# A change to a kernel

A Trainium2 kernel in Tile. Each change is traced through the code before it is run; then its result is given, and at the end why.

## The inputs

From the reference program:

~~~python
D_MODEL = 1024
BATCH = 1
SEQ = 2048
DEPTH = 1
CHUNK = 64
POOL_WIDTH = D_MODEL // 2
POOL_GROUPS = 4
POOL_GROUP_DIM = POOL_WIDTH // POOL_GROUPS
POOL_WINDOWS = (2, 4, 8, 16)
CONV_WIDTH = D_MODEL // 2
CONV_K = 31
D_FF = 4 * D_MODEL
IN_COLS = POOL_WIDTH + 2 * CONV_WIDTH + 2 * D_MODEL
EPS = 1e-6
kernel_name = "hybrid_pool_conformer_conv_gated_block"
_drawn_inputs = setup_inputs
def setup_inputs(seed: int = 0) -> dict:
    key = jax.random.key(seed)
    ks = jax.random.split(key, 20)
    L, D = DEPTH, D_MODEL
    nrm = lambda k, shape, fan_in: jax.random.normal(k, shape, jnp.float32) * (fan_in ** -0.5)
    gain = lambda k, shape: 1.0 + 0.05 * jax.random.normal(k, shape, jnp.float32)
    return {
        "x": jax.random.normal(ks[0], (BATCH, SEQ, D), jnp.float32),
        "norm_mix_pre": gain(ks[1], (L, D)),
        "w_in": nrm(ks[2], (L, D, IN_COLS), D),
        "pool_w": nrm(ks[3], (L, POOL_GROUPS, POOL_GROUP_DIM, POOL_GROUP_DIM), POOL_GROUP_DIM),
        "pool_scale": gain(ks[4], (L, POOL_WIDTH)),
        "w_pool_out": nrm(ks[5], (L, POOL_WIDTH, D), POOL_WIDTH),
        "conv_w": nrm(ks[6], (L, CONV_K, CONV_WIDTH), CONV_K),
        "conv_b": 0.02 * jax.random.normal(ks[7], (L, CONV_WIDTH), jnp.float32),
        "conv_ln_g": gain(ks[8], (L, CONV_WIDTH)),
        "conv_ln_b": 0.02 * jax.random.normal(ks[9], (L, CONV_WIDTH), jnp.float32),
        "w_conv_out": nrm(ks[10], (L, CONV_WIDTH, D), CONV_WIDTH),
        "w_o": nrm(ks[11], (L, D, D), D),
        "norm_mix_post": gain(ks[12], (L, D)),
        "norm_mlp_pre": gain(ks[13], (L, D)),
        "w_up": nrm(ks[14], (L, D, D_FF), D),
        "w_down": nrm(ks[15], (L, D_FF, D), D_FF),
        "norm_mlp_post": gain(ks[16], (L, D)),
    }
def setup_inputs(seed=0):
    import zlib
    import numpy as np
    out = dict(_drawn_inputs(seed))
    spreads = {}
    factors = {'conv_b': 3.583, 'conv_ln_b': 6.818}
    for name, (base, spread) in spreads.items():
        noise = np.random.default_rng([zlib.crc32(name.encode()), seed]).standard_normal(out[name].shape)
        drawn = base * np.exp(spread * noise) if base else spread * noise
        out[name] = __import__('jax').numpy.asarray(drawn.astype(out[name].dtype))
    for name, factor in factors.items():
        out[name] = (out[name] * factor).astype(out[name].dtype)
    return out
~~~

## The kernel

This version passes the check below. Parts that the changes do not touch are left out, as marked.

~~~python
from contextlib import ExitStack, contextmanager, nullcontext
import concourse.bass as bass
import concourse.tile as tile
from concourse import mybir
from concourse._compat import with_exitstack
from concourse.masks import make_identity
F32 = mybir.dt.float32
F32R = mybir.dt.float32r
I32 = mybir.dt.int32
AF = mybir.ActivationFunctionType
ALU = mybir.AluOpType
NOSYNC = mybir.DependencyInfo(mybir.DependencyClass.NoSync, mybir.DependencyReason.SCHED_ONLY)
P = 128
D = 1024
SEQ = 2048
T = 512
TB = 1024
NB = SEQ // TB
DC = D // P
CPS = DC // 2
# ... lines 21 to 29 left out
URGENT = 1500
# ... lines 31 to 37 left out
C_POST = 24
C_MPRE = 32
# ... lines 40 to 49 left out
def f32(ap):
    return ap.bitcast(F32)
@with_exitstack
def block_kernel(
    ctx: ExitStack,
    tc: tile.TileContext,
    xt: bass.AP,
# ... lines 57 to 60 left out
    w_o: bass.AP,
# ... lines 62 to 65 left out
):
    nc = tc.nc
    def pool(name, bufs, stack=ctx, **kw):
# ... lines 69 to 71 left out
    p_dram = pool("dram", 1, space=bass.MemoryType.DRAM)
    p_sm = pool("psm", 2)
    p_wr = pool("pwr", 4)
    p_ws = pool("pws", 2)
# ... lines 76 to 80 left out
    def nm(s):
        seq[0] += 1
        return f"{s}_{seq[0]}"
    def mk(pl, tag, dt=F32, shape=(P, TB)):
        return pl.tile(list(shape), dt, tag=tag, name=nm(tag))
    def dram(tag, shape=(P, TB), dt=F32):
        return p_dram.tile(list(shape), dt, tag=nm(tag), name=nm(tag))
    def two(ap):
        return ap.rearrange("p (c t) -> p c t", c=2)
    def per_token(ap):
        return ap.unsqueeze(1).to_broadcast([P, 2, T])
    def add(o, a, b):
        return nc.vector.tensor_tensor(o, a, b, op=ALU.add)
    def sub(o, a, b):
        return nc.vector.tensor_tensor(o, a, b, op=ALU.subtract)
    def mul(o, a, b):
        return nc.vector.tensor_tensor(o, a, b, op=ALU.mult)
    def load(o, src):
# ... lines 99 to 104 stand in the diff
    def mark(i):
        marks[i.ins.engine] = i.ins
        return i
    def ordered(i):
        to = marks.get(mybir.EngineType.PE)
        if to is not None:
            tc.add_manual_dep(i.ins, to.name, NOSYNC, reason="main line")
        return i
    class InOrder:
        def __init__(self, *engines):
            self.engines, self.last = engines, {}
            self.skip()
        def skip(self):
# ... lines 118 to 126 left out
    def behind():
        traced = nc.cur_bb.bb.instructions
        last, at = traced[-1], dict(marks)
        yield
        start = next(k for k in reversed(range(len(traced))) if traced[k] is last) + 1
        for i in traced[start:]:
            to = at.get(i.engine, at.get(mybir.EngineType.PE))
            if to is not None:
                tc.add_manual_dep(i, to.name, NOSYNC, reason="background")
# ... lines 136 to 139 left out
    inv_d = p_const.tile([P, 1], F32, tag="invd", name="inv_d")
    nc.gpsimd.memset(inv_d, 1.0 / D)
    inv_c = p_const.tile([P, 1], F32, tag="invc", name="inv_c")
    nc.gpsimd.memset(inv_c, 1.0 / CW)
    vd = [dram("vd", (P, TAPS - 1 + SEQ)) for _ in range(CC)]
    ud = [dram("ud", (P, HALO + SEQ)) for _ in range(CC)]
    def clear_halos():
        zero = mk(p_ws, "ws")[:, : TAPS - 1]
        nc.gpsimd.memset(zero, 0.0)
        for c in range(CC):
            aside(vd[c][:, : TAPS - 1], zero)
            aside(ud[c][:, :HALO], zero[:, :HALO])
    sad, sbd, mad, x1d = (
        {(b, c, t): dram(tag) for b in range(NB) for c in range(CPS) for t in (0, 1)}
        for tag in ("sad", "sbd", "mad", "x1d")
    )
    yd, zd, mxd = (
        {(b, c, p): dram(tag, dt=dt) for b in range(NB) for c in range(CC) for p in parts}
        for tag, dt, parts in (("yd", F32, (0,)), ("zd", F32, (0,)), ("mxd", F32, (0,)))
# ... lines 159 to 162 left out
    def split(src, pl, tag):
        hi = mk(pl, tag, F32R)
        lo = mk(pl, tag, F32R)
        nc.scalar.copy(hi, src)
        sub(lo, src, f32(hi))
        return hi, lo
    def split_w(src, n=TB, low=None, home=None):
        hi = mk(*(home or (p_wh, "wh")), F32R)
        lo = mk(*(home or (p_wl, "wl")), F32R)
        nc.scalar.copy(hi[:, :n], src[:, :n])
        if low is None:
            sub(lo[:, :n], src[:, :n], f32(hi[:, :n]))
        else:
            load(f32(lo), low)
        return hi, lo
    ahead = [AHEAD]
    def load_w(src, key):
        with tc.high_priority(offset=ahead[0]):
            raw = mk(p_wr, "wr")
            load(raw, src)
            known = kept.get((key, "low"))
            w = split_w(raw) if known is None else None
            if key is None:
                return w
        if w is None:
            with tc.high_priority(offset=260):
                w = split_w(raw, low=known)
        if known is None:
            kept[key, "low"] = dram("kept")
            later.append((kept[key, "low"], f32(w[1])))
        return w
    kept, later, due = {}, [], []
    def flush():
        while due:
            load(*due.pop())
        due.extend(later)
        later.clear()
# ... lines 200 to 203 left out
    def matmuls(ps, w, at, rhs, start=True, stop=True, main=True):
        order = passes(len(rhs))
        for n, (wp, k, xp) in enumerate(order):
            i = nc.tensor.matmul(
                ps,
                w[wp][:, (at + k) * P : (at + k + 1) * P],
                rhs[k][xp],
                start=start and n == 0,
                stop=stop and n == len(order) - 1,
                skip_group_check=True,
            )
            if main and n == 0:
                ordered(i)
        return i
    def psum(lab):
        return ps_mm.tile([P, TB], F32, tag="mm", name=nm(lab))
    def cell_rhs(cells):
        return [
            tuple(part[:, c * T : (c + 1) * T] for part in cell) for cell in cells for c in (0, 1)
        ]
    def product(ps, w, cells, start=True, stop=True):
        rhs = cell_rhs(cells)
        i = [matmuls(half_of(ps, q), w, 4 * q, rhs, start, stop) for q in (0, 1)]
        mark(i[1])
# ... lines 228 to 233 left out
    def weight_parts(src, key, b, keep, raw):
        s = {}
        def get(q):
            if q not in raw:
                raw[q] = mk(p_wr, "wr")
                load(raw[q], src[q])
            return raw[q]
        def minus(a, b, op=sub):
            o = mk(p_ws, "ws")
            op(o, a, b)
            return o
        def source(i):
            if i in (1, 2, 4):
                return get({1: 0, 2: 1, 4: 3}[i])
            if (key, i, "sum") in kept and b:
                if ("s", i) not in raw:
                    raw["s", i] = mk(p_wr, "wr")
                    load(raw["s", i], kept[key, i, "sum"])
                return raw["s", i]
            if i == 7:
                return minus(get(0), get(2))
            if i in (5, 6) and 1 not in s:
                s[1] = minus(get(2), get(3), add)
            if i == 6:
                s[2] = minus(s[1], get(0))
                return s[2]
            if i == 5:
                return s[1]
            return minus(get(1), s[2])
# ... lines 263 to 286 left out
    def token_parts(ops, raw, pl, tag, tmp, order=(1, 2, 5, 6, 3, 7, 4)):
# ... lines 288 to 305 left out
        of = {
            1: lambda j: raw(*B[0][j]),
            2: lambda j: raw(*B[2][j]),
            5: first,
            6: second,
            8: lambda j: raw(*B[1][j]),
# ... lines 312 to 317 left out
    class Parts:
        def __init__(self, gen):
            self.ops = {}
            self.gen = gen(self.ops)
        def step(self):
            next(self.gen, None)
        def some(self, raw, n):
            self.raw = raw
            for _ in range(n):
                self.step()
        def need(self, i):
            while len(self.ops.get(i, ())) < 2:
                next(self.gen)
            return self.ops[i]
    class Octet:
        def __init__(self, src, u, b, parts, sink, lab, keep=None, raw=None):
# ... lines 334 to 375 left out
    class Plain:
# ... lines 377 to 380 left out
        def get(self, q):
            self.raw[q] = mk(p_wr, "wr")
            load(self.raw[q], self.src[q])
# ... lines 384 to 386 left out
        def weight(self, m, t, k):
            q = 2 * m + k
            low = kept.get((self.key, (1, 2, "21", 4)[q], "low")) if t else None
# ... lines 390 to 449 left out
    def run_octets(octets, bg, left=None, soon=3):
# ... lines 451 to 458 left out
    G = T // P
    def small(tag, n, dt=F32):
        return mk(p_sm, tag, dt, (P, 2 * G))[:, :n]
    def root_acc(st, ss, inv_n, at=0, start=None, stop=True):
# ... lines 463 to 480 left out
    def root_pe(*ss, inv_n):
        st = root_psum()
        for t, s in enumerate(ss):
            root_acc(st, s, inv_n, t * G)
        return st[:, : len(ss) * G]
    def root_dve(st, q=None):
        n = st.shape[1]
        def sm(tag, dt=F32):
            return small(tag, n, dt)
        a = sm("sa")
        if q is None:
            nc.vector.tensor_scalar(a, st, EPS, None, op0=ALU.add)
        else:
            t = sm("s1")
            mul(t, st, q)
            t2 = sm("s2")
            mul(t2, t, q)
            nc.vector.tensor_scalar(a, t2, SQ**-2, EPS, op0=ALU.mult, op1=ALU.add)
        y = sm("sy", I32)
        nc.vector.tensor_scalar(y, a.bitcast(I32), -0.5, MAGIC, op0=ALU.mult, op1=ALU.add)
        y = f32(y)
        def step(op, x, c, z, tag, o=ALU.mult):
            r = sm(tag)
            nc.vector.scalar_tensor_tensor(r, x, c, z, op0=op, op1=o)
            return r
        h = sm("s1")
        mul(h, y, y)
        h2 = sm("s2")
        mul(h2, h, a)
        h = step(ALU.add, h2, -10.0 / 3.0, h2, "s1")
        y = step(ALU.add, h, 5.0, y, "sy")
        h = sm("s1")
        mul(h, y, y)
        h = step(ALU.mult, h, -0.5 * 0.375**3, a, "s2")
        y = step(ALU.add, h, 1.5 * 0.375, y, "sy")
        if q is not None:
            y2 = sm("sy")
            mul(y2, y, q)
            y = y2
        return y
    def root_short(a, scale):
# ... lines 522 to 524 left out
        def step(op, x, c, z, tag, o=ALU.mult):
            r = sm(tag)
            nc.vector.scalar_tensor_tensor(r, x, c, z, op0=op, op1=o)
            return r
# ... lines 529 to 557 left out
    def spread_whole(y):
        rb = mk(ps_rb, "rb", F32, (P, T))
# ... lines 560 to 565 left out
    def spread_pe(dg, w=None, order=False):
        rb = mk(ps_rb, "rb", F32, (P, T))
# ... lines 568 to 584 left out
        with tc.high_priority(offset=URGENT):
            return spread_pe(spread_dve(root_dve(st), tmp))
    def spread_steps(y, tmp, lag, got):
        halves = range(y.shape[1] // G)
        dgs = [spread_dve(y[:, t * G : (t + 1) * G], tmp) for t in halves]
        yield lag
        for t in halves:
            got(t, spread_pe(dgs[t]))
    def inv_rms_steps(ss, inv_n, tmp, lag, got):
        st = root_pe(*ss, inv_n=inv_n)
        yield lag
        yield from spread_steps(root_dve(st), tmp, lag, got)
    class Squares:
        def __init__(self, tmp):
            self.tmp, self.ss = tmp, None
        def add(self, src, scale=1.0, own=False):
            sq = src if own else mk(*self.tmp)
            nc.scalar.activation(sq, src, AF.Square, scale=scale)
            if self.ss is None:
                self.ss = sq
            else:
                add(self.ss, self.ss, sq)
        def total(self):
            o = self.ss[:, :T]
            add(o, o, self.ss[:, T:])
            return o
    def none():
# ... lines 612 to 614 left out
    early = ExitStack()
# ... lines 616 to 619 left out
    BIG, TR = (p_big, "big"), (p_tr, "tr")
    W = HALO + TB
    def tr(dt=F32):
        return mk(*TR, dt)
    nc.scalar.activation(small("s1", G), f32(ones)[:, :G], AF.Sigmoid)
    whole = tr()[:, :P]
# ... lines 626 to 630 left out
    def gained(dst, src, gain, c):
        for i in (0, 1):
            s = slice(i * T, (i + 1) * T)
            nc.scalar.activation(dst[:, s], src[:, s], AF.Copy, scale=col(gain + 2 * c + i))
    def lazily(make):
        kept = {}
        def get(c, t):
            if (c, t) not in kept:
                kept[c, t] = make(c, t)
            return kept[c, t]
        return get
# ... lines 642 to 648 left out
        with tc.high_priority(offset=URGENT):
# ... lines 650 to 659 left out
    class FirstNorm:
        def __init__(self, t, r):
            self.t, self.r = t, r[:, t * T : (t + 1) * T]
        def squares(self):
            sq = Squares(TR)
# ... lines 665 to 678 left out
        def spread(self):
            rb = spread_pe(self.dg, order=True)
# ... lines 681 to 708 left out
    def in_stats(b):
        r = mk(p_ss, "r", F32, (P, W))[:, :TB]
        for t in (0, 1):
            sq = Squares(TR)
# ... lines 713 to 718 left out
            ss = sq.total()
            yield 3
            def got(_, rb):
                nc.scalar.copy(r[:, t * T : (t + 1) * T], rb)
            yield from inv_rms_steps([ss], inv_d, TR, 4, got)
        r_in[b] = r
    def input_parts(b, ops):
        x = load_x(b, {})
        r = r_in[b]
        def make(c, t):
            gained(x[c, t], x[c, t], C_PRE, c)
            mul(two(x[c, t]), two(x[c, t]), per_token(r[:, t * T : (t + 1) * T]))
            return x[c, t]
# ... lines 732 to 738 left out
    def glu(b, parts):
        def one(u):
            sg = {}
# ... lines 742 to 779 left out
        def get(c):
            v = window(TAPS - 1 + TB)
            load(v, vd[c][:, b * TB : b * TB + TAPS - 1 + TB])
            return v
# ... lines 784 to 811 left out
    def norm_steps(b, lag):
# ... lines 813 to 822 left out
        for t in (0, 1):
            s = slice(t * T, (t + 1) * T)
            rb = mk(ps_rb, "rb", F32, (P, T))
            nc.tensor.matmul(rb, ones, sh[:, s], start=True, stop=False)
            nc.tensor.matmul(rb, ones, sl[:, s], start=False, stop=True)
            nc.scalar.activation(mu[:, s], rb, AF.Copy, scale=1.0 / CW)
        yield 1
        ss = mk(p_ss, "sm")
        for c in range(CC):
            if c + 2 < CC:
                prefetch(c + 2)
            sub(y[c], y[c], mu)
            load(yd[b, c, 0], y[c])
            sq = ss if c == 0 else tr()
            nc.scalar.activation(sq, y[c], AF.Square)
            if c % 2:
                yield 1
            if c:
                add(ss, ss, sq)
        yield lag
        r = mk(p_ss, "r", F32, (P, W))[:, :TB]
        halves = [ss[:, t * T : (t + 1) * T] for t in (0, 1)]
        def got(t, rb):
            nc.scalar.copy(r[:, t * T : (t + 1) * T], rb)
        yield from inv_rms_steps(halves, inv_c, TR, lag, got)
        prefetch(0)
        yield 1
        sg = {}
        for c in range(CC + 1):
            if c < CC:
                if c + 1 < CC:
                    prefetch(c + 1)
                mul(y[c], y[c], r)
                sg[c] = tr()
                nc.scalar.activation(
                    sg[c], y[c], AF.Sigmoid, scale=col(C_LG + c), bias=col(C_LB + c)
# ... lines 859 to 862 left out
            if c:
                mul(y[c - 1], y[c - 1], sg[c - 1])
# ... lines 865 to 867 left out
    def pool_weight():
        raw = mk(p_wr, "wr")[:, :CW]
        load(raw, w_pool)
        nc.scalar.copy(pw[0], raw)
        sub(pw[1], raw, f32(pw[0]))
    def pool_steps(b, alone):
        def get(g):
            s, u = window(W), tr()
            load(s, ud[g][:, b * TB : b * TB + W])
            load(u, ud[g][:, HALO + b * TB : HALO + b * TB + TB])
            return s, u
        s, u = get(0)
        yield 1
        for g in range(CC):
            w, m = WINDOWS[g], 1
            while m < w:
                lo = HALO - (w - 2 * m)
                s2 = window(W) if alone or m in (2, 8) else mk(p_ss, "r", F32, (P, W))
                add(s2[:, lo:], s[:, lo:], s[:, lo - m : W - m])
                s, m = s2, 2 * m
                yield
            if b == 0:
                mul(
# ... lines 891 to 900 left out
            hl = split(u, *TR)
# ... lines 902 to 904 left out
            ps = psum("mix")
# ... lines 906 to 908 left out
            o = tr()
            nc.scalar.activation(o, ps, AF.Copy, scale=col(C_PSC + g))
            yield
            load(mxd[b, g, 0], o)
            yield
    def cell_of(d, homes):
        hi, lo = (mk(*home, F32R) for home in homes)
        load(f32(lo), d)
        return hi, lo
    def parted(hi, lo):
        nc.scalar.copy(hi, f32(lo))
        sub(lo, f32(lo), f32(hi))
        return hi, lo
    def fetch(d, b):
        with tc.high_priority(offset=60):
            cells = [cell_of(d[b, c, 0], (BIG, BIG)) for c in range(CC)]
            return [parted(*c) for c in cells]
    def fetch_spread(d, b):
        homes = [BIG] * CC + [(p_ws, "ws")] * 2 + [TR] * 2
        cells = [cell_of(d[b, c, 0], (homes[c], homes[CC + c])) for c in range(CC)]
        return [parted(*c) for c in cells]
    def half(cells, t):
        return [tuple(p[:, t * T : (t + 1) * T] for p in hl) for hl in cells]
    def ahead_by_one(keys, fetch_one, n=1):
        coming = []
        for i, k in enumerate(keys):
            while len(coming) <= n and i + len(coming) < len(keys):
                coming.append(fetch_one(keys[i + len(coming)]))
            yield k, coming.pop(0)
    def branch_a(b, mixed, bg):
        def gate_of(k):
            sg = tr()
            with tc.high_priority(offset=150) if b else nullcontext():
                load(sg, sad[(b, *k)])
            return sg
        keys = [(c, t) for c in range(CPS) for t in (0, 1)]
        for (c, t), sg in ahead_by_one(keys, gate_of, 2):
            if t == 0:
                w = load_w(w_po[c], ("po", c))
            ps = psum("A")
            for q in (0, 1):
                i = matmuls(ps[:, q * T : (q + 1) * T], w, CC * q, half(mixed, t))
            mark(i)
            flush()
            with tc.high_priority(offset=URGENT):
                mark(mul(sg, ps, sg))
            load(mad[b, c, t], sg)
            bg()
    def merge(b, bg, made=none):
# ... lines 958 to 967 stand in the diff
            if t == 0:
                w = load_w(w_co[c], ("co", c))
            ps = psum("B")
            for q in (0, 1):
# ... lines 972 to 1043 stand in the diff
        raw = lambda c, t: cells[c, t]
        t1, t2 = {}, {}
        def minus(a, b, home=TR):
            o = mk(*home)
            sub(o, a, b)
            return o
        def part(i, j, x):
            ops.setdefault(i, []).append(split(x, *BIG))
        J = (0, 1)
        for j in J:
            part(1, j, raw(j, 0))
            yield
        for j in J:
            t1[j] = minus(raw(j, 1), raw(j, 0), BIG)
        yield
        for j in J:
            part(2, j, raw(2 + j, 0))
            yield
        for j in J:
            t2[j] = minus(raw(2 + j, 1), t1[j], BIG)
            part(6, j, t2[j])
            yield
        for j in J:
            part(7, j, minus(raw(2 + j, 1), raw(j, 1)))
            yield
        for j in J:
            part(4, j, minus(raw(2 + j, 0), t2[j]))
            yield
        for j in J:
            part(5, j, t1[j])
            yield
# ... lines 1075 to 1117 stand in the diff
        def hold(key, p):
            held[key] = tr()
            mark(nc.scalar.copy(held[key], p))
        def sink(c, t, p, s):
            o[c, t] = mk(*BIG)
            if s is not None:
                with tc.high_priority(offset=300):
                    mark(add(o[c, t], p, s))
                p = o[c, t]
            sq[t].add(p)
            gained(o[c, t], p, C_POST, c)
        def fetch_x(t):
            for c in range(CPS):
                x[c, t] = mk(*BIG)
                load(x[c, t], xt[b, c, t])
        def roots(t):
            def got(_, rb):
                rbs[t] = rb
            with tc.high_priority(offset=URGENT):
                st = root_pe(sq[t].total(), inv_n=inv_d)
                g = spread_steps(root_dve(st), None, 1, got)
                next(g)
            yield 1
            drain(g)
        chain = None
        STEPS, MADE = {(1, 4): 1, (0, 5): 2}, ((0, 3), (1, 3))
        for n, (u, i) in enumerate(WO):
            w, ops = weight[u](i), cells.need(i)
            cells.need(WO[min(n + 3, len(WO) - 1)][1])
            k = (u, {1: "x", 2: "z", 6: "x", 7: "x", 4: "x", 5: "y", 3: "y"}[i])
            if i in (1, 2, 5):
                ps[k] = psum("wo")
            p = ps[k]
            product(p, w, ops, start=i in (1, 2, 5), stop=i in (2, 4, 3))
            flush()
            if i in (1, 6, 7):
                hold((u, i), p)
            elif i == 2:
                sink(u, 0, p, held[u, 1])
            elif i == 4:
                sink(u + 2, 0, p, None)
            elif i == 5:
                sink(u + 2, 1, p, held[u, 7])
            else:
# ... lines 1162 to 1169 stand in the diff
                fetch_x(1)
            with behind():
                for _ in range(STEPS.get((u, i), 0)):
# ... lines 1173 to 1178 stand in the diff
        for t in (0, 1):
            sq = Squares(buf)
            for c in range(0, CPS, 2):
                x = [mk(*buf) for _ in (0, 1)]
                for i in (0, 1):
                    load(x[i], x1d[b, c + i, t])
                yield 2
                sq.add(x[0], own=True)
                sq.add(x[1], own=True)
            yield 1
            ss = sq.total()
            yield 3
            if st is None:
                st = root_psum()
            root_acc(st, ss, inv_d, t * G)
        yield 1
        if b:
# ... lines 1196 to 1199 left out
            mul(f, f, f)
        r = root_dve(st[:, : 2 * G])
        q = p_const.tile([P, 2 * G], F32, tag=f"q{b}", name=f"q{b}")
        mul(q, r, r)
# ... lines 1204 to 1206 left out
    def mlp_up(b, parts):
        def one(u):
            f, other = {}, {}
            late = (b and u >= 2) or u >= 4
            def fetch_other():
# ... lines 1212 to 1215 left out
                ):
                    other[k] = fo()
                    load(other[k], fd[at])
            def sink(m, t, ps, s):
                o = tr()
                if s is not None:
                    mark(add(o, ps, s))
                    ps = o
                mark(nc.scalar.activation(o, ps, AF.Relu))
                nc.scalar.activation(o, o, AF.Square)
                f[m, t] = o
                def keep(i, cell, how=load):
                    fd[b, u, i] = dram("fd")
# ... lines 1229 to 1231 left out
                if b and (m, t) == (0, 0):
                    for k, d in other.items():
                        if k == "T4":
                            sub(d, d, other["T2"])
                        else:
                            sub(d, o, d)
                        keep(k, d, aside)
                if len(f) == 3 and (1, 0) not in f:
                    d = tr()
                    sub(d, f[1, 1], f[0, 1])
                    keep("t3", d)
                    if late:
                        sub(f[0, 1], f[0, 1], f[0, 0])
                        keep("t1", f[0, 1])
                    if late:
                        e = f["e"] = tr()
                        add(e, d, f[0, 0])
                        keep("t2", e)
                if late and (m, t) == (1, 0):
                    h = tr()
                    sub(h, o, f["e"])
# ... lines 1253 to 1259 left out
    class Lane:
        def __init__(self, rate, *gens):
            self.rate, self.gens, self.credit, self.wait = rate, list(gens), 0, 0
        def __call__(self):
# ... lines 1264 to 1267 left out
            while self.credit >= 1 and self.gens:
                self.credit -= 1
                n = next(self.gens[0], 0)
# ... lines 1271 to 1275 left out
        def empty(self):
            with behind():
                for g in self.gens:
                    drain(g)
            self.gens = []
    lanes = []
    def bg():
        with behind():
            for lane in lanes:
                lane()
    def drain(gen):
        for _ in gen:
            pass
    def empty():
        for lane in lanes:
            lane.empty()
        lanes.clear()
    def run(*octets, **left):
        run_octets([o for group in octets for o in group], bg, **left)
    ahead[0] = 45
    cells0 = lazily(first_cell)
    parts = Parts(lambda ops: first_parts(ops, cells0))
# ... lines 1298 to 1302 left out
    def opening():
        act = InOrder(mybir.EngineType.Activation)
        idle(20, root_psum())
        with tc.high_priority(offset=URGENT):
            halves = o1.by_halves(0, 0, 0)
            parts.step()
            next(halves)
            parts.need(("u", 0))
            drain(halves)
# ... lines 1312 to 1317 left out
        o1.run((0, 0, 0), None, none)
        o1.run((0, 0, 1), None, none)
        with tc.high_priority(offset=URGENT):
# ... lines 1321 to 1326 left out
        o1.run((1, 0, 0), None, none)
        idle(IDLE[2], root_psum(), marks[mybir.EngineType.PE])
        with tc.high_priority(offset=URGENT):
# ... lines 1330 to 1336 left out
        o1.run((1, 0, 1), None, none)
        with tc.high_priority(offset=URGENT):
# ... lines 1339 to 1345 left out
        o2.run(1, None, none)
        with tc.high_priority(offset=URGENT):
# ... lines 1348 to 1351 left out
        o2.run(2, None, none)
        dve.skip()
        with tc.high_priority(offset=URGENT):
# ... lines 1355 to 1358 left out
    with behind():
# ... lines 1360 to 1362 left out
    def then(f, o, at=4):
# ... lines 1364 to 1370 left out
    def after_glu():
        ahead[0] = AHEAD
        lanes.append(tail)
    def more():
        pool_weight()
        tail.gens.append(chain_of(pool_steps(0, True), conv_steps(0, (1, 2, 3), False)))
        tail.rate = 3
    pi = pool_in(0, parts)[0]
    run_first(o1, then(lambda: lanes.append(stats), then(after_glu, o2, 6)), bg, dve)
# ... lines 1380 to 1387 left out
    mixed = fetch(mxd, 0)
    parts = Parts(lambda ops: input_parts(1, ops))
    lanes.clear()
    branch_a(0, mixed, parts.step)
# ... lines 1392 to 1402 left out
    def pooling():
        lanes[0].rate = 2.8
        lanes.append(Lane(1.7, pool_steps(1, False)))
        lanes.append(Lane(1.5, behind_all(conv_steps(1, (0, 1, 2, 3)), "conv", ("windows", 1))))
    pi = pool_in(1, parts)[0]
    g1 = glu(1, parts), gate(1, parts, 3, sad, "ga", "lows")
    run(
        [then(pooling, then(parting, pi, 5))],
        g1[0],
        g1[1],
        gate(1, parts, 5, sbd, "gb", "sums"),
    )
    conv1 = lanes.pop()
# ... lines 1416 to 1427 stand in the diff
    n = [0]
    def step():
        n[0] += 1
        if n[0] <= 3:
            with behind():
                next(chain, None)
        else:
            parts.step()
    parts.need(2)
    branch_a(1, mixed, step)
    conv1.rate = 1.2
    conv1.gens.append(norm_steps(1, 2))
    lanes.append(conv1)
    level = {}
    def level_weights(part, n, home, third=None):
        def get(s, o, home):
            t = home()
            (load if part == 1 else aside)(t, w_down[2 * s + o, part - 1])
            return t
        def kept_as(k, t):
            level[part, k, n] = dram("level")
            aside(level[part, k, n], t)
        a21, a22 = get(n, 1, home), get(n + 2, 1, home)
        yield 1
        a11 = get(n, 0, third or home)
# ... lines 1453 to 1457 left out
        sub(a21, a11, a21)
        kept_as(7, a21)
        yield
        sub(a11, a22, a11)
        kept_as(6, a11)
        a12 = get(n + 2, 0, home)
        yield part
        sub(a12, a12, a11)
# ... lines 1466 to 1470 left out
    lanes.append(Lane(1, when_idle(level_weights(2, 0, window, lambda: mk(p_y, "y")), 42)))
# ... lines 1472 to 1477 left out
    early.close()
    p_fo = pool("pfo", 6)
    def fo(dt=F32):
        return mk(p_fo, "fo", dt)
    LAST = SLABS - 1
    SHARED, ALONE = (5, 6, 3, 7), (4,)
    FO = (p_fo, "fo")
# ... lines 1485 to 1488 left out
    def weight_down(i, s, o, home=None):
        def get(q):
            t = mk(p_wr, "wr")
            load(t, w_down[2 * s + o, q] if isinstance(q, int) else wsum[s, o])
            return t
        def joined(op, p, q):
            t = mk(p_ws, "ws")
            op(t, get(p), get(q))
            if i in (5, 6):
                wsum[s, o] = dram("wsum")
                load(wsum[s, o], t)
            return t
        with tc.high_priority(offset=AHEAD):
            if i == 5:
                return split_w(joined(add, 2, 3))
            if i == 6:
                return split_w(joined(sub, "sum", 0))
            if i == 3:
                return split_w(joined(sub, 1, "sum"))
            if i == 7:
                return split_w(joined(sub, 0, 2))
            return split_w(get({1: 0, 2: 1, 4: 3}[i]), home=home)
    def token_cells(s, i, b, home=TR, hi_home=BIG):
# ... lines 1512 to 1521 left out
        with tc.high_priority(offset=AHEAD):
            cells = []
            for j in (0, 1):
                u = 2 * s + j
                lo = mk(*home, F32R)
                t = f32(lo)
                load(t, fd[b, u, a])
                if m is not None:
                    t2 = mk(*home)
                    load(t2, fd[b, u, m])
                    (add if i == 6 else sub)(t2, t, t2)
                    t = t2
                    if i == 6:
                        t4 = mk(*FO)
                        load(t4, fd[b, u, (1, 0)])
                        sub(t4, t4, t)
                        fd[b, u, "t4"] = dram("fd")
                        aside(fd[b, u, "t4"], t4)
                hi = mk(*hi_home, F32R)
                nc.scalar.copy(hi, t)
                sub(lo, t, f32(hi))
                cells.append((hi, lo))
        return cells
    acc = {}
    def down_product(s, i, b, w, cells):
        first = s == 0 or (s, i, b) == (1, *FILL[1:])
        for o in (0, 1):
            if first and i in SHARED and o and b:
                acc[o, b] = (root_psum(), root_psum())
            elif first:
                acc[o, b] = psum("down")
# ... lines 1553 to 1555 left out
            bg()
    c00, c01, c11, u = {}, {}, {}, {}
    def last_product(i, o, b, ps):
        k = o, b
        def taken(c):
            c[k] = mk(*BIG)
            for h, p in spans(ps):
                mark(nc.scalar.copy(c[k][:, h], p))
# ... lines 1564 to 1582 left out
    class Finish:
# ... lines 1584 to 1594 left out
        def steps(self, lag, sooner=0, behind_total=3):
            sq = Squares(FO)
# ... lines 1597 to 1602 left out
            with tc.high_priority(offset=sooner):
                ss = sq.total()
# ... lines 1605 to 1618 left out
        def first_squares(self):
            sq = Squares(FO)
# ... lines 1621 to 1630 left out
    def at_end(f, w, cells):
# ... lines 1632 to 1634 left out
        ps = psum("down")
        first = psum("rb")
        rbs = {}
        line = InOrder(
            mybir.EngineType.PE, mybir.EngineType.DVE, mybir.EngineType.Activation
        )
        line.last[mybir.EngineType.PE] = marks[mybir.EngineType.PE]
# ... lines 1642 to 1651 left out
        def joined(h):
            of = ps[:, h * T : (h + 1) * T].rearrange("p (c t) -> p c t", c=2)
            add(at(y, h), at(y, h), of)
        def squared(h):
            sq = mk(*FO)[:, :T].rearrange("p (c t) -> p c t", c=2)
# ... lines 1657 to 1689 left out
        with tc.high_priority(offset=URGENT):
# ... lines 1691 to 1693 left out
            sq = squared(0)
# ... lines 1695 to 1712 left out
            sq = squared(1)
            sums(1, [sq[:, 0], sq[:, 1]], st, False, True)
            idle(IDLE[1], first[:, :T])
            rbs[1] = spread_whole(root(st))
            for n in f.order[:2]:
# ... lines 1718 to 1720 left out
                load(two(out[f.b, n, f.t])[:, :, HT:], x)
            scaled = {}
            for k, n in enumerate(f.order[2:]):
                scaled[n] = ps[:, k * T : (k + 1) * T].rearrange("p (c t) -> p c t", c=2)
                mul(
                    scaled[n], at(f.ready[n], 1),
                    rbs[1][:, :HT].unsqueeze(1).to_broadcast([P, 2, HT]),
# ... lines 1728 to 1731 left out
            load(two(out[f.b, n, f.t])[:, :, HT:], x)
            for i, queue in enumerate((store, load)):
                x = at(f.x[c], 1)[:, i]
                add(x, x, scaled[c][:, i])
                queue(two(out[f.b, c, f.t])[:, i, HT:], x)
# ... lines 1737 to 1744 left out
    def fill_cells():
        fill["cells"] = token_cells(*FILL, FO, FO)
    def filler():
        s, i, b = FILL
        cells = fill.pop("cells")
        for o in (0, 1):
            w = weight_down(i, s, o)
            ps = psum("down")
            product(ps, w, cells)
            t = tr()
            mark(nc.scalar.copy(t, ps))
            fill[o, b] = dram("acc")
            store(fill[o, b], t)
            bg()
    LEVEL = ORDER
    def level_weight(part, p, n):
        with tc.high_priority(offset=AHEAD):
            t = mk(p_wr, "wr")
            o = {1: 2 * n, 2: 2 * (n + 2), 4: 2 * (n + 2) + 1}.get(p)
            load(t, level[part, p, n] if o is None else w_down[o, part - 1])
            return split_w(t)
    def level_cell(part, p, u):
        cell, T = {1: ((0, 0), "T"), 2: ((1, 0), "V")}[part]
        b, at, k = {
            1: (0, 0, cell), 2: (0, SLABS, cell), 3: (1, SLABS, cell),
            5: (1, 0, T + "1"), 6: (1, SLABS, T + "2"), 7: (1, SLABS, T + "3"),
            4: (1, SLABS, T + "4"),
        }[p]
        return fd[b, u + at, k]
    def level_loads(part, p, homes, units=range(SLABS)):
        with tc.high_priority(offset=AHEAD):
            los = [mk(*homes, F32R) for _ in units]
# ... lines 1777 to 1779 left out
    def level_cells():
        def get(u, which):
            b, v = {22: (1, u + SLABS), 12: (1, u), 11: (0, u), 21: (0, u + SLABS)}[which]
            t = mk(*(BIG if u % 2 else FO))
            aside(t, fd[b, v, (1, 0)])
            return t
        def kept_as(k, v, t):
            fd[1, v, k] = dram("fd")
            aside(fd[1, v, k], t)
# ... lines 1789 to 1793 left out
        for u in range(SLABS):
            there = {}
            for k in NEED:
                if u + 1 < SLABS:
                    there[k] = get(u + 1, k)
                if k == 22:
                    t = mk(*(BIG if u % 2 else FO))
                    sub(t, here[22], here[12])
                    kept_as("V3", u + SLABS, t)
                elif k == 12:
                    sub(here[12], here[12], here[11])
                    kept_as("V1", u, here[12])
                elif k == 11:
                    sub(here[22], here[22], here[12])
                    kept_as("V2", u + SLABS, here[22])
                else:
                    sub(here[21], here[21], here[22])
# ... lines 1811 to 1813 left out
    def level_parts(los, sooner=AHEAD):
        with tc.high_priority(offset=sooner):
            return [parted(mk(*BIG, F32R), lo) for lo in los]
    sums_of, taken_of = {}, {}
    def level_product(p, w, cells):
        a = {1: "x", 2: "z", 6: "x", 7: "x", 4: "x", 5: "y", 3: "y"}[p]
        if p in (1, 2, 5):
            sums_of[a] = psum("down")
        ps = sums_of[a]
        for n in (0, 1):
# ... lines 1824 to 1827 left out
            if n == 0:
                bg()
        with tc.high_priority(offset=AHEAD):
            if p in (1, 5, 6, 4):
                o = taken_of[p] = mk(*BIG)
                mark(nc.scalar.copy(o, ps))
                if p == 4:
                    c00[1, 0] = o
            else:
                of, k = {2: (1, (0, 0)), 7: (5, (1, 1)), 3: (6, (0, 1))}[p]
                c00[k] = taken_of[of]
                mark(add(c00[k], ps, c00[k]))
        bg()
    def level_half(p, n, w, cells):
        a = {1: "x", 2: "z", 6: "x", 7: "x", 4: "x", 5: "y", 3: "y"}[p]
        if p in (1, 2, 5) and n == 0:
            sums_of[a] = psum("down")
        ps = sums_of[a]
        product(
            ps, w, cells, start=p in (1, 2, 5) and n == 0, stop=p in (2, 4, 3) and n == 1
        )
        if n:
            k = {1: (0, 0), 2: (0, 0), 6: (0, 1), 3: (0, 1), 5: (1, 1), 7: (1, 1), 4: (1, 0)}[p]
            with tc.high_priority(offset=AHEAD):
                mark(add(c00[k], c00[k], ps))
# ... lines 1853 to 1867 stand in the diff
    then(lambda: lanes.extend([Lane(1, chain_of(level_weights(1, 0, fo), level_weights(1, 1, fo), scales()))]), octs[1], 1)
    got = []
    then(lambda: got.append(level_loads(1, LEVEL[0], BIG)), octs[-1], 5)
    then(lambda: got.append(level_loads(1, LEVEL[1], BIG)), octs[-1], 3)
    then(lambda: got.append(level_parts(got.pop(0), 40)), octs[-1], 7)
    run(octs, soon=2)
    empty()
    coming = got
    w = [level_weight(1, LEVEL[0], k) for k in (0, 1)]
    here, coming = coming[0], coming[1:]
    for n, p in enumerate(LEVEL):
        with behind():
            if n + 1 < len(LEVEL):
# ... lines 1881 to 1884 left out
            if n + 2 < len(LEVEL):
                coming.append(level_loads(1, LEVEL[n + 2], (BIG, TR, BIG, TR, BIG)[n]))
            else:
                coming.append(token_cells(*jobs[n + 2 - len(LEVEL)], BIG))
# ... lines 1889 to 1891 left out
    at = next(n for n, job in enumerate(jobs) if job[1] in ALONE)
# ... lines 1893 to 1895 left out
    def loads_at(n):
        if n < len(items) and n not in loads:
            loads[n] = True
            if len(items[n]) == 3:
                split_of[n] = token_cells(*items[n], BIG if n < 4 else TR)
            else:
                p, h = items[n]
                loads[n] = level_loads(2, p, BIG if n % 4 < 2 else TR, range(2 * h, 2 * h + 2))
# ... lines 1904 to 1908 left out
    for n, item in enumerate(items[:-SLABS]):
        if len(item) == 2:
# ... lines 1911 to 1915 left out
            with behind():
# ... lines 1917 to 1927 left out
        if item == (1, 3, 0):
            for o in (0, 1):
                t = fo()
                load(t, fill[o, 0])
                add(u[o, 0], u[o, 0], t)
        if item == PREPARE:
            lanes.append(Lane(1.2, chain_of(level_weights(2, 1, fo), level_cells())))
        if (s, i, b) == (0, ALONE[0], 0):
            lanes.append(Lane(3, fin[0, 0].steps(2, 150)))
# ... lines 1937 to 1939 left out
        with behind() if n < 8 else nullcontext():
# ... lines 1941 to 1951 left out
    lanes.append(Lane(2, fin[1, 0].first_squares()))
    for n, (s, i, b) in enumerate(END):
        if n == 0:
            acc[0, b] = psum("down")
        end.append(coming.pop(0))
        product(acc[0, b], weight_down(i, s, 0), end[n], start=n == 0, stop=s == LAST)
        if n + 2 < SLABS:
            coming.append(token_cells(*END[n + 2]))
        w = [weight_down(i, n, 1, BIG)] if n == 0 else w + [weight_down(i, n, 1, BIG)]
        if s == LAST:
            last_product(i, 0, b, acc[0, b])
        bg()
    empty()
    at_end(fin[1, 0], w, end)
def kernel(**inputs):
# ... lines 1967 to 2003 left out
    arrays = {
        "xt": g["x"].reshape(NB, 2, T, CPS, 2, P).transpose(0, 3, 1, 5, 4, 2).reshape(NB, CPS, 2, P, TB),
# ... lines 2006 to 2016 left out
    args = [nc.dram_tensor(k, a.shape, F32, kind="ExternalInput").ap() for k, a in arrays.items()]
    args.append(nc.dram_tensor("out", (NB, CPS, 2, P, TB), F32, kind="ExternalOutput").ap())
# ... lines 2019 to 2023 left out
~~~

## The check

Each version is built for the chip and then run in the instruction-level simulator with its race detector on. The run must end, and the outputs must be finite and agree with the reference within bounds. A version can fail by a data race, a semaphore race, a deadlock, NaN or inf, wrong values, a read of memory that it has not written, or a refusal by the build. The simulator fills memory that was never written with NaN and refuses most reads of bytes that still belong to an earlier tile. Tile gives a tile its slot at its first write; tiles of one tag take their slots in the order in which the code first writes them, while other ready work may be reordered; a deadlock over slots is found when the kernel is built.

## Change 1, to the kernel above

~~~diff
--- before.py
+++ after.py
@@ -99,6 +99,8 @@
         return nc.sync.dma_start(o, src)
     def aside(o, src):
         return nc.gpsimd.dma_start(o, src)
+    def joined(o, src):
+        return nc.gpsimd.dma_start(o, src, accum_op=ALU.add)
     def store(o, src):
         return nc.scalar.dma_start(o, src)
     marks = {}
@@ -958,10 +960,11 @@
         z = fetch(zd, b)
         merged = {}
         def gate_of(k):
-            sg, ma = tr(), tr()
+            sg, ma = tr(), tr() if b else None
             with tc.high_priority(offset=100) if b else nullcontext():
                 load(sg, sbd[(b, *k)])
-                load(ma, mad[(b, *k)])
+                if b:
+                    load(ma, mad[(b, *k)])
             return sg, ma
         keys = [(c, t) for c in range(CPS) for t in (0, 1)]
         for (c, t), (sg, ma) in ahead_by_one(keys, gate_of, 1 + b):
@@ -972,72 +975,18 @@
                 i = matmuls(ps[:, q * T : (q + 1) * T], w, CC * q, half(z, t))
             mark(i)
             flush()
-            mark(mul(sg, ps, sg))
+            merged[c, t] = mk(*BIG)
             if b:
-                merged[c, t] = mk(*BIG)
+                mark(mul(sg, ps, sg))
                 add(merged[c, t], sg, ma)
                 made(merged, {(1, 1): 2, (2, 0): 1, (2, 1): 1, (3, 0): 1}.get((c, t), 0))
             else:
-                add(sg, sg, ma)
-                merged[c, t] = split(sg, *BIG)
+                mark(mul(merged[c, t], ps, sg))
+                joined(merged[c, t], mad[(b, c, t)])
+                made(merged, {(2, 0): 1, (2, 1): 1, (3, 0): 1, (3, 1): 2}.get((c, t), 0))
             bg()
         return merged
     q2, floors = {}, {}
-    def out_proj(b, merged, halves, bg, made, early=none):
-        o, x, rbs = {}, {}, {}
-        chain = None
-        def make(c, t):
-            mul(two(o[c, t]), two(o[c, t]), per_token(rbs[t]))
-            add(x[c, t], x[c, t], o[c, t])
-            aside(x1d[b, c, t], x[c, t])
-            gained(o[c, t], x[c, t], C_MPRE, c)
-            return o[c, t]
-        raw = lazily(make)
-        for ts in halves:
-            sq = {t: Squares(TR) for t in ts}
-            for c in range(CPS):
-                ws = [load_w(w_o[c % 2, 2 * (c // 2) + i], ("wo", c, i)) for i in (0, 1)]
-                for t in ts:
-                    ps = psum("wo")
-                    for i in (0, 1):
-                        for k in (0, 1):
-                            i_mm = matmuls(
-                                ps[:, i * T : (i + 1) * T], ws[k], 4 * i,
-                                cell_rhs([merged[2 * k + j, t] for j in (0, 1)]),
-                                start=k == 0, stop=k == 1,
-                            )
-                    mark(i_mm)
-                    flush()
-                    o[c, t] = mk(*BIG)
-                    sq[t].add(ps)
-                    gained(o[c, t], ps, C_POST, c)
-                    bg()
-                    if (c, t) == (1, 1):
-                        early()
-                    if chain is not None:
-                        with behind():
-                            if next(chain, 0) == 0 and c >= 2:
-                                made(raw, 2)
-            for t in ts:
-                for c in range(CPS):
-                    x[c, t] = mk(*BIG)
-                    aside(x[c, t], xt[b, c, t])
-            def roots(ts=ts, sq=sq):
-                def got(k, rb):
-                    rbs[ts[k]] = rb
-                with tc.high_priority(offset=URGENT):
-                    ss = [sq[t].total() for t in ts]
-                if ts == halves[-1]:
-                    yield 1
-                with tc.high_priority(offset=URGENT):
-                    st = root_pe(*ss, inv_n=inv_d)
-                    y = root_dve(st)
-                    g = spread_steps(y, None, 1, got)
-                    next(g)
-                yield 1
-                drain(g)
-            chain = roots()
-        return chain
     WO = tuple((o, i) for i in ((1, 2),) for o in (0, 1) for i in (1, 2))
     WO += tuple((o, i) for i in (6, 7, 4, 5, 3) for o in (0, 1))
     def merged_parts(ops, cells):
@@ -1075,43 +1024,54 @@
         for j in J:
             part(3, j, raw(2 + j, 1))
             yield
-    def out_weights(u):
-        src, s = w_o[u], {}
-        def get(q):
-            t = mk(p_wr, "wr")
+    def out_weights(b, u):
+        src = w_o[u]
+        def get(q, home=(p_wr, "wr")):
+            t = mk(*home)
             load(t, src[q])
             return t
         def source(i):
-            if i == 6:
-                s[1], s[2] = fo(), fo()
-                add(s[1], get(2), get(3))
-                sub(s[2], s[1], get(0))
-                return s[2]
-            if i == 5:
-                return s[1]
-            if i == 3:
-                sub(s[2], get(1), s[2])
-                return s[2]
-            if i == 7:
+            if i in (6, 5):
+                t = get(2)
+                joined(t, src[3])
+                if i == 6:
+                    sub(t, t, get(0))
+                return t
+            if i in (3, 7):
                 t = mk(p_ws, "ws")
-                sub(t, get(0), get(2))
+                if i == 3:
+                    s2 = mk(p_wr, "wr")
+                    load(s2, kept["wo", u, "sum"])
+                    sub(t, get(1), s2)
+                else:
+                    sub(t, get(0), get(2))
                 return t
             return get({1: 0, 2: 1, 4: 3}[i])
-        low = {1: (u, 0), 2: (u, 1), 4: (u + 2, 1)}
         def part(i):
             with tc.high_priority(offset=AHEAD):
-                known = kept[("wo", *low[i]), "low"] if i in low else None
-                return split_w(source(i), low=known)
+                if b and i == 6:
+                    t = mk(p_wr, "wr")
+                    load(t, kept["wo", u, "sum"])
+                else:
+                    t = source(i)
+                w = split_w(t, low=kept.get(("wo", u, i)))
+            if not b:
+                kept["wo", u, i] = dram("kept")
+                later.append((kept["wo", u, i], f32(w[1])))
+                if i == 6:
+                    kept["wo", u, "sum"] = dram("kept")
+                    later.append((kept["wo", u, "sum"], t))
+            return w
         return part
-    def out_proj_2(b, cells, made):
+    def out_proj_2(b, cells, made, at, bg=none):
         o, x, rbs = {}, {}, {}
         sq = {t: Squares(TR) for t in (0, 1)}
-        weight = [out_weights(u) for u in (0, 1)]
+        weight = [out_weights(b, u) for u in (0, 1)]
         ps, held = {}, {}
         def make(c, t):
             mul(two(o[c, t]), two(o[c, t]), per_token(rbs[t]))
             add(x[c, t], x[c, t], o[c, t])
-            load(x1d[b, c, t], x[c, t])
+            (load if b else aside)(x1d[b, c, t], x[c, t])
             gained(o[c, t], x[c, t], C_MPRE, c)
             return o[c, t]
         raw = lazily(make)
@@ -1162,8 +1122,8 @@
                 sink(u, 1, p, held[u, 6])
             if (u, i) == (0, 4):
                 fetch_x(0)
-            if (u, i) == (0, 7):
-                fill_cells()
+            if (u, i) in at:
+                at[u, i]()
             if (u, i) == (1, 4):
                 chain = roots(0)
             if (u, i) == (1, 5):
@@ -1173,6 +1133,7 @@
                     next(chain, 0)
                 if (u, i) in MADE:
                     made(raw, 2)
+            bg()
         return roots(1)
     def mlp_scale(b, buf):
         st = None
@@ -1416,12 +1377,18 @@
     empty()
     conv1.rate = 0.5
     lanes.append(conv1)
-    merged = merge(0, bg)
+    cells = {}
+    merged = Parts(lambda ops: merged_parts(ops, cells))
+    def made(whole, n):
+        cells.update(whole)
+        for _ in range(n):
+            merged.step()
+    cells.update(merge(0, bg, made))
     fetched = []
     conv1.rate = 6
     parts = Parts(lambda ops: token_parts(ops, lambda c, t: parts.raw(c, t), *BIG, TR))
-    chain = out_proj(
-        0, merged, ((0,), (1,)), bg, parts.some, lambda: fetched.extend(fetch_spread(mxd, 1))
+    chain = out_proj_2(
+        0, merged, parts.some, {(1, 4): lambda: fetched.extend(fetch_spread(mxd, 1))}, bg
     )
     lanes.clear()
     mixed = fetched
@@ -1853,15 +1820,11 @@
             if p in (2, 3, 7, 4):
                 fin[k[1], 0].ready[k[0]] = c00[k]
         bg()
-    cells = {}
+    cells.clear()
     merged = Parts(lambda ops: merged_parts(ops, cells))
-    def made(whole, n):
-        cells.update(whole)
-        for _ in range(n):
-            merged.step()
     cells.update(merge(1, none, made))
     parts = Parts(lambda ops: token_parts(ops, lambda c, t: parts.raw(c, t), *BIG, TR))
-    chain = out_proj_2(1, merged, parts.some)
+    chain = out_proj_2(1, merged, parts.some, {(0, 7): fill_cells})
     lanes += [Lane(1, chain)]
     filler()
     octs = mlp_up(1, parts)
~~~

### Trace

**Step 1. The hunks.**
- `joined` is a new gpsimd DMA with `accum_op=ALU.add`.
- `merge`, `gate_of`: for b=0, `ma` becomes `None` and `mad` is not loaded into TR.
- `merge`, body: for b=0, `merged[c, t]` is one raw BIG tile that receives `ps*sg`, then an accumulate from `mad`; `made` is called with steps at four keys.
- `out_proj` is removed.
- `out_weights(b, u)`: the `fo()` tiles become `wr` tiles, plus `ws` for products 3 and 7. New DRAM tiles are kept under `("wo", u, i)` and `("wo", u, "sum")`.
- `out_proj_2` gains `at` and `bg`; the x1d write goes through `aside` for b=0.
- The call for block 0 uses `merged_parts` and `out_proj_2`, with `fetch_spread(mxd, 1)` hooked at (1,4).
- The call for block 1 hooks `fill_cells` at (0,7). `cells` and `made` move earlier.

**Step 2. Is `joined` legal and ordered?** `nc.gpsimd.dma_start(o, src, accum_op=ALU.add)` is SWDGE. The Trainium skill's DMA page ties accumulation during DMA to the gpsimd path, and it warns that an accumulate beside another access of the same bytes loses data unless the earlier DMA's semaphore is waited for. In `merge` the prior writer of `merged[c, t]` is `mark(mul(merged[c, t], ps, sg))`. In `source` it is `load(t, src[q])`, followed by `joined(t, src[3])` on the same tile. Both are write-after-write pairs on one tile, for which Tile generates the wait. The source `mad[(b, c, t)]` is a DRAM tile written by `load(mad[b, c, t], sg)` in `branch_a`. All operands are F32, so there is no cast. The nested `joined` functions in `weight_down` and `at_end` are local and do not replace this one.

**Step 3. The conditional tuple.** `sg, ma = tr(), tr() if b else None` parses as `(tr(), (tr() if b else None))`. For b=0 `ma` is never used afterwards. This closes at once.

**Step 4. Does `made` step `merged_parts` before its cells exist?** For b=0 the first step comes at (2,0), when (0,0) to (1,1) and (2,0) are present. Trip 1 is `part(1, 0, raw(0, 0))`; trip 2, at (2,1), is `part(1, 1, raw(1, 0))`. Trip 3, at (3,0), makes `t1[0]` and `t1[1]` from (0,1), (0,0), (1,1) and (1,0). At (3,1) two trips give `part(2, 0, raw(2, 0))` and `part(2, 1, raw(3, 0))`. Each key is present because `cells.update(whole)` runs first. The `merged` inside `made` is the enclosing Parts, not merge's dict. For b=1 `cells.clear()` and the new Parts are seen through the same closure. No read goes astray.

**Step 5. Weight arithmetic.** Product 6 formerly used src2+src3−src0; now `t=get(2)`, plus src3 by accumulate, minus `get(0)`. Product 5 is src2+src3 without the subtraction. Product 3 is `get(1)` minus the kept sum, and that sum is the `t` of product 6. These are the old values.

**Step 6. Is the kept sum written before it is read?** WO runs (0,1),(0,2),(1,1),(1,2),(0,6),(1,6),(0,7),(1,7),(0,4),(1,4),(0,5),(1,5),(0,3),(1,3). At (0,6) `later` receives the low and the sum. The `flush()` of that trip moves them to `due`, and the flush at (1,6) issues `load(*due.pop())`. For u=1 the store comes at (0,7). In block 0 the reads are at (0,3) and (1,3), traced well after, on a tracked DRAM tile. The `wr` slot of `t` stays held until that store, but the store depends only on `t`, so it can be scheduled without later `wr` tiles. The suspicion ends there.

**Step 7. Is `fo` missing in block 0?** `p_fo` is created after `early.close()`, after the new first call. The new `out_weights` takes no `fo()` tile, and `fill_cells` is hooked only in the second call. The call for block 0 does not touch that pool.

**Step 8. The `ws` slots: can product 3 get one in block 0?** The pool is `p_ws = pool("pws", 2)`, so tag "ws" has two slots. Its takers in order are:
- (0,7) and (1,7): `t = mk(p_ws, "ws")`, then `sub(t, get(0), get(2))`. Each is released once `split_w` has read it.
- (1,4): the `at` hook runs `fetch_spread(mxd, 1)`. With CC=4 the homes are four BIG, two ws, two TR, so `homes[CC + c]` gives the lo parts of cells 0 and 1 the two ws slots. Their first writes are `load(f32(lo), d)`.
- (0,3): `source(3)` asks for `t = mk(p_ws, "ws")`, first written by `sub(t, get(1), s2)`. The third ws tile in line has to wait for one of the two lo tiles.
- (1,3): a fourth, in the same way.

High priority cannot move (0,3) ahead, since tiles of one tag are first written in code order.

**Step 9. When are the two lo tiles released?** They are part of `fetched`, then `mixed = fetched`, read by `branch_a(1, mixed, step)` in `matmuls(ps[...], w, CC * q, half(mixed, t))`. `half` slices both members of each pair, and `rhs[k][xp]` picks hi or lo. The body of `passes` is left out; the (hi, lo) split exists so that lo enters a product. A release follows all accessors, so it follows those matmuls.

**Step 10. Can those matmuls run before product (0,3)?** In `matmuls`, `if main and n == 0: ordered(i)` adds a dependency on the last PE mark, and `product` ends with `mark(i[1])`. The chain therefore runs from (0,3) to (1,3) to the later marked products and `branch_a(1)`. The matmuls of (0,3) need `split_w(t)`, whose `nc.scalar.copy` reads `t`, the tile without a slot.

The cycle is: the ws tile of (0,3) waits for the lo release; the release waits for `branch_a(1)`; that waits on the main line for product (0,3); product (0,3) waits for its ws tile. TensorE's in-order matmuls offer no way round either.

**Step 11. Why did the removed code not meet this?** The old `out_proj` called `early()` at (1,1), and its remaining weights came from `load_w`, which takes `wr` and the split homes, not `ws`. For block 1, `fill_cells` places cells in FO, so `ws` stays free there. The collision exists only in the new block 0 call.

**Step 12. Remaining places, briefly.** The BIG slot count is in lines left out, so no total can be formed. `aside(x1d...)` is a plain write to a tracked DRAM tile. The `bg()` moved into each trip adds only lane steps.

**Step 13. Weighing.** The accumulating DMAs, the step counts and the kept sums all close. The ws slots do not: two slots are held by data first consumed after the product that asks for a third. This does not depend on timing. The forecast is that the build finds a slot deadlock before any simulation. The only reservation is the unprinted `passes`.

Verdict before the run: it deadlocks (chance of passing: 4 in 100).

### Result

The version deadlocked.

~~~text
DeadlockException: Deadlock detected!
Tile ws_1331_5931 (needed by I-5936, InstTensorTensor from kernel.py::95) is waiting for a slot of tag 'ws' of pool 'pws' (bufs=2); all of that tag's slots are held by ws_1290_5766, ws_1292_5769.
Tile wr_1360_6071 (needed by I-6072, InstDMACopy from kernel.py::99) is waiting for a slot of tag 'wr' of pool 'pwr' (bufs=4); all of that tag's slots are held by wr_1332_5932, wr_1333_5934, wr_1345_5999, wr_1346_6001.
If the tiles on a line above must be live at the same time, raise bufs= for their tag or give some of them another tag.
  line 1982, in kernel: with tile.TileContext(nc) as tc:
~~~

## Trying a fix

Steps 8 to 10 found it: `ws_1331_5931` is product (0,3)'s difference, and its two holders are the lo tiles that `fetch_spread` placed. The `wr` line follows from it: operands of (0,3) and (1,3) wait there. Product 3 must need no `ws` slot; its loaded `wr` operand can hold the difference.

~~~diff
--- before.py
+++ after.py
@@ -1038,12 +1038,12 @@
                     sub(t, t, get(0))
                 return t
-            if i in (3, 7):
+            if i == 3:
+                t, s2 = get(1), mk(p_wr, "wr")
+                load(s2, kept["wo", u, "sum"])
+                sub(t, t, s2)
+                return t
+            if i == 7:
                 t = mk(p_ws, "ws")
-                if i == 3:
-                    s2 = mk(p_wr, "wr")
-                    load(s2, kept["wo", u, "sum"])
-                    sub(t, get(1), s2)
-                else:
-                    sub(t, get(0), get(2))
+                sub(t, get(0), get(2))
                 return t
             return get({1: 0, 2: 1, 4: 3}[i])
~~~

Product 3 now takes two `wr` tiles and no `ws` tile, so (0,3) and (1,3) no longer wait for the cells of `branch_a(1)`. The two products need at most the four `wr` slots, and each operand is released by the subtraction or the split. The in-place subtraction has the form that product 6 uses. The risk is a later shortage of TR or BIG slots, whose counts are not printed, or a race that the deadlock hid. Chance of passing: 71 in 100.

The patched version passed the check.

The run confirms that without the "ws" tile of product 3 the build finishes and the check passes; the patched version was not run on a chip. The patch cures the fault. It gives up an early release: the `get(1)` slot of "wr" now stays taken until the split. "Product 3 must need no `ws` slot" is too strong: other `homes` in `fetch_spread` might also serve, untried.

## Why change 1 failed

Tiles whose last readers come later on the main line must not together hold every slot of a tag that an earlier product still asks for. The rule comes from the slot count in `pool("pws", 2)` and the order that `ordered` and `mark` impose. Before the change, the deleted `out_proj` took its weights by `load_w`, which uses no "ws" tile, and `out_proj_2` ran only for block 1.

On a chip. The build stops while the instructions are being ordered, so no program exists and nothing reaches a chip.

The trace in hindsight. The forecast of a deadlock was right, and by the right cause. Steps 8 to 10 decided it, and they hold. They left out the second line of the message, the shortage in "wr", which came with the first and went with it. Step 9 rested on the unprinted body of `passes`; the message, which still counts both "ws" slots as held, fits its reading. Step 8's CC=4 agrees with `CONV_WIDTH` of 512 over `P` of 128. The deadlocked build could not test the values behind steps 2 and 6, on the accumulating DMAs and the kept sums. The patched version keeps both and passed as a whole, though no run tested them alone.

To carry over. When a fetch is hooked into a loop earlier than its data is used, list the tags its tiles occupy and check whether any later trip before their last reader asks for a slot of the same tag when they leave none free.
